# A change to a kernel

A Trainium2 kernel in raw Bass. Each change is traced through the code before it is run; then its result is given, and at the end why.

## The inputs

From the reference program:

~~~python
D_MODEL = 1024
BATCH = 1
SEQ = 256
DEPTH = 2
GRID_W = 64
CTX_LEN = 256
ROPE_BASE = 10000.0
EPS = 1e-6
N_MOD = 6
N_EVEN = (DEPTH + 1) // 2
N_ODD = DEPTH // 2
ATTN_BLK = 128
CONV_W = 4
CONV_PAD = (2, 1)
MLA_HEADS = 8
MLA_NOPE = 64
MLA_ROPE = 32
MLA_QK = MLA_NOPE + MLA_ROPE
MLA_V = 64
MLA_Q_RANK = 384
MLA_KV_RANK = 256
LRU_WIDTH = 512
LRU_BLOCKS = 8
LRU_BLOCK_DIM = LRU_WIDTH // LRU_BLOCKS
LRU_C = 8.0
AB_IN = MLA_Q_RANK + MLA_KV_RANK + MLA_ROPE + 2 * LRU_WIDTH
AB_OUT = MLA_HEADS * MLA_V + LRU_WIDTH
SWA_HEADS = 8
SWA_KV_HEADS = 2
SWA_HD = 64
WINDOW = 128
SSD_HEADS = 8
SSD_HD = 64
SSD_INNER = SSD_HEADS * SSD_HD
SSD_STATE = 128
SSD_GROUPS = 2
SSD_CHUNK = 128
SSD_CONV_DIM = SSD_INNER + 2 * SSD_GROUPS * SSD_STATE
CD_IN = SWA_HEADS * SWA_HD + 2 * SWA_KV_HEADS * SWA_HD + SSD_INNER + SSD_CONV_DIM + 2 * SSD_HEADS
CD_OUT = SWA_HEADS * SWA_HD + SSD_INNER
N_EXPERTS = 32
N_GROUPS = 4
EXPERTS_PER_GROUP = N_EXPERTS // N_GROUPS
TOP_K = 2
~~~

The reference program's inputs, by name, type and shape:

~~~text
x: float32 [1, 256, 1024]
c: float32 [1, 1024]
ctx: float32 [1, 256, 1024]
c_ctx: float32 [1024]
ada_w: float32 [2, 1024, 6144]
ada_b: float32 [2, 6144]
norm1_g: float32 [2, 1024]
norm2_g: float32 [2, 1024]
ab_w_in: float32 [1, 1024, 1696]
ab_w_out: float32 [1, 1024, 1024]
mla_q_norm_g: float32 [1, 384]
mla_w_q_up: float32 [1, 384, 768]
mla_kv_norm_g: float32 [1, 256]
mla_w_kv_up: float32 [1, 256, 1024]
mla_q_head_g: float32 [1, 96]
mla_k_head_g: float32 [1, 96]
lru_conv_w: float32 [1, 4, 512]
lru_conv_b: float32 [1, 512]
lru_w_a: float32 [1, 2, 8, 64, 64]
lru_b_a: float32 [1, 2, 512]
lru_w_x: float32 [1, 2, 8, 64, 64]
lru_b_x: float32 [1, 2, 512]
lru_lambda: float32 [1, 2, 512]
cd_w_in: float32 [1, 1024, 2320]
cd_w_out: float32 [1, 1024, 1024]
swa_q_head_g: float32 [1, 64]
swa_k_head_g: float32 [1, 64]
swa_sink: float32 [1, 8]
ssd_conv_w: float32 [1, 4, 1024]
ssd_conv_b: float32 [1, 1024]
ssd_a_log: float32 [1, 2, 8]
ssd_dt_bias: float32 [1, 2, 8]
ssd_d: float32 [1, 2, 8]
ssd_norm_g: float32 [1, 512]
router_w: float32 [1024, 32]
router_b: float32 [32]
moe_w_gate: float32 [2, 32, 1024, 512]
moe_w_up: float32 [2, 32, 1024, 512]
moe_w_down: float32 [2, 32, 512, 1024]
~~~

## The kernel

This version passes the check below. Parts that the changes do not touch are left out, as marked.

~~~python
import numpy as np
from contextlib import ExitStack
import concourse.bass as bass
from concourse import mybir
F32 = mybir.dt.float32
I32 = mybir.dt.int32
U32 = mybir.dt.uint32
ALU = mybir.AluOpType
ACT = mybir.ActivationFunctionType
AX = mybir.AxisListType
P = 128
D = 1024
KC = D // P
SEQ = 256
NT = 4
LT = SEQ // P
T = NT * P
NMOD = 6
EPS = 1e-6
BANK = 512
QR, KVR, RP = 384, 256, 32
NH, NOPE, QK, VD = 8, 64, 96, 64
# ... lines 23 to 27 left out
NE, NG, EPG, TOPK, DE = 32, 4, 8, 2, 512
MB = 32
MAXB = [(n * TOPK) // MB + NE for n in (2 * SEQ, SEQ)]
CB = P // MB
BIG = 1.0e30
class Chain:
    def __init__(self, engine, sem):
        self.engine, self.sem, self.n = engine, sem, 0
    def step(self, ins):
        self.n += 1
        ins.then_inc(self.sem, 1)
        self.engine.wait_ge(self.sem, self.n)
    def go(self, ins):
        self.n += 1
        ins.then_inc(self.sem, 1)
    def wait(self):
        self.engine.wait_ge(self.sem, self.n)
def cut(region, offset, *dims):
    n = int(np.prod(dims))
    flat = region[:, offset:offset + n]
    if len(dims) == 1:
        return flat
    names = "abcd"[:len(dims)]
    spec = f"p ({' '.join(names)}) -> p {' '.join(names)}"
    return flat.rearrange(spec, **{k: v for k, v in zip(names[1:], dims[1:])})
class Core:
    def __init__(self, nc, ctx, ins, outs):
        self.nc, self.ctx, self.i, self.o = nc, ctx, ins, outs
        self.n_sem, self.stage_sems = 0, []
        def sb(name, n, dt=F32, rows=P):
            return ctx.enter_context(nc.sbuf_tensor("sb_" + name, [rows, n], dt))
# ... lines 59 to 61 left out
        self.ht_flat = sb("ht", NT * D)
        self.scr = sb("scratch", 15360)
        self.x = cut(self.x_flat, 0, NT, D)
        self.h = cut(self.h_flat, 0, NT, D)
        self.ht = cut(self.ht_flat, 0, KC, T)
        self.ident = sb("ident", P)
        self.cols_ab = sb("cols_ab", 49)
        self.cols_cd = sb("cols_cd", 44)
        self.stat = sb("stat", 184)
        self.bound = sb("bound", 34, I32, 1)
        self.slot = sb("slot", 2 * NT, U32)
        self.wsel = sb("wsel", 2 * NT)
        self.ps = [ctx.enter_context(nc.psum_tensor(f"bank{b}", [P, BANK], F32)) for b in range(8)]
        self.mod = nc.dram_tensor("mod", [2, 2 * NMOD * D], F32).ap()
        self.sorted_out = nc.dram_tensor("sorted_out", [(MAXB[0] + 1) * MB, D], F32).ap()
# ... lines 77 to 88 left out
            def _(pool):
                self.nc.clear_and_free_semaphores(self.stage_sems)
        self.stage_sems = []
    def bank(self, b, *dims):
        return cut(self.ps[b], 0, *dims)
class Modulation:
# ... lines 95 to 102 left out
        self.bias = tables[:, 0:self.n * P]
# ... lines 104 to 107 left out
    def preset_tables(self, done):
        self.c.nc.gpsimd.memset(self.bias, 0.0).then_inc(done, 1)
        self.c.nc.gpsimd.memset(self.gain, 1.0).then_inc(done, 1)
    def spread_columns(self, done):
        step, v = self.c.dve_chain.step, self.c.nc.vector
# ... lines 113 to 116 left out
    def load_weights(self, engine, a, done):
        layer, ch = self.chunks[a]
# ... lines 119 to 122 left out
    def load_tables(self, engine, done):
        i, Q = self.c.i, self.Q
        for q in range(Q):
            at = 0
            for layer, lo, hi in self.segments:
                src = i["ada_b"][layer].rearrange("(ch q n) -> q ch n", q=Q, n=P)[q]
                engine.dma_start(self.rows_of(self.bias, q, at, at + hi - lo), src[lo:hi].partition_broadcast(2)).then_inc(done, 16)
                at += hi - lo
            for pair in range(len(self.scales) // 2):
                layer, ch = self.chunks[self.scales[2 * pair]]
# ... lines 133 to 141 left out
    def finish(self, a, bank, done):
        v = self.c.nc.vector
        part = self.bias[:, a * P:(a + 1) * P]
        last = v.tensor_tensor(part, self.c.ps[bank][:, 0:P], part, ALU.add)
# ... lines 146 to 150 left out
    def store(self, engine, done):
        for q in range(self.Q):
            at = 0
            for layer, lo, hi in self.segments:
                dst = self.c.mod[:, layer * NMOD * D:(layer + 1) * NMOD * D].rearrange("s (ch q n) -> q s ch n", q=self.Q, n=P)[q]
                engine.dma_start(dst[:, lo:hi], self.rows_of(self.bias, q, at, at + hi - lo)).then_inc(done, 16)
                at += hi - lo
def first_stage(c, md):
# ... lines 159 to 173 left out
    streams = [(c.ident[:], i["ident"]), (c.x[:, 0:LT, :], i["x"].rearrange("b (t p) d -> p (b t) d", p=P)),
# ... lines 175 to 179 left out
    with nc.Block() as block:
        @block.sync
        def _(sp):
            sp.dma_start(cond[:, 0, :], i["c"].rearrange("b (p k) -> p (b k)", k=KC)).then_inc(cond_in, 16)
            sp.dma_start(cond[:, 1, :], i["c_ctx"].rearrange("(p k) -> p k", k=KC)).then_inc(cond_in, 16)
            for a in range(md.n):
                if a >= len(md.ring):
                    sp.wait_ge(product, a - len(md.ring) + 1)
                md.load_weights(sp, a, w_in[a])
            sp.wait_ge(row_done, md.n)
            md.store(sp, stored)
            sp.wait_ge(stored, 16 * md.Q * len(md.segments))
        @block.gpsimd
        def _(pool):
            md.preset_tables(preset)
        @block.scalar
        def _(act):
            act.wait_ge(cond_in, 32)
            nc.scalar.activation(md.silu[:, :, :], cond[:, :, :], ACT.Silu).then_inc(cond_ready, 1)
            act.wait_ge(preset, 2)
            md.load_tables(act, tables_in)
            for dst, src in vectors + streams:
                act.dma_start(dst, src).then_inc(loaded, 16)
            act.wait_ge(tables_in, 16 * md.n_loads)
            act.wait_ge(loaded, n_setup)
        @block.tensor
        def _(pe):
            pe.wait_ge(columns, 1)
            for a in range(md.n):
                pe.wait_ge(w_in[a], 16)
                md.product(a, a).then_inc(product, 1)
            pe.wait_ge(loaded, n_setup)
            nc.tensor.transpose(c.ps[4][:, 0:49], ab, c.ident[0:49, 0:49])
            nc.tensor.transpose(c.ps[4][:, 64:108], cd, c.ident[0:44, 0:44]).then_inc(rows_t, 1)
        @block.vector
        def _(dve):
            dve.wait_ge(cond_ready, 1)
            md.spread_columns(columns)
            dve.wait_ge(tables_in, 16 * md.n_loads)
            for a in range(md.n):
                dve.wait_ge(product, a + 1)
                md.finish(a, a, row_done)
            dve.wait_ge(rows_t, 1)
            c.dve_chain.step(nc.vector.tensor_copy(c.cols_ab[:], c.ps[4][:, 0:49]))
            c.dve_chain.step(nc.vector.tensor_copy(c.cols_cd[:], c.ps[4][:, 64:108]))
def mod_row(c, stream, layer, slot, n=1):
    at = (layer * NMOD + slot) * D
    return c.mod[stream, at:at + n * D].partition_broadcast(P)
def norm_stage(c, layer, half, tiles, prefetch=None, at=0):
    nc = c.nc
    streams = sorted({t // LT for t in tiles})
    gs = [cut(c.scr, at + s * 2 * D, 2, D) for s in range(2)]
    ss = c.stat[:, 0:NT]
    n = len(tiles)
    mod_in, sums, mean, root, h_ready, turned, ht_ready = (
        c.sem(x) for x in ("mod_in", "square_sums", "mean_ready", "root_ready", "h_ready", "h_turned", "ht_ready"))
    with nc.Block() as block:
        @block.sync
        def _(sp):
            for s in streams:
                sp.dma_start(gs[s].rearrange("p a b -> p (a b)"), mod_row(c, s, layer, 3 * half, 2)).then_inc(mod_in, 16)
            if prefetch:
                prefetch(sp)
        @block.scalar
        def _(act):
            for t in tiles:
                nc.scalar.activation(c.h[:, t, :], c.x[:, t, :], ACT.Square, accum_out=ss[:, t:t + 1]).then_inc(sums, 1)
            act.wait_ge(mean, 1)
            nc.scalar.activation(ss[:, 0:n], ss[:, 0:n], ACT.Sqrt).then_inc(root, 1)
            for t in tiles:
                act.wait_ge(turned, t + 1)
                for q in range(2):
                    b = 2 * (t % 2) + q
                    last = nc.scalar.activation(c.ht[:, 4 * q:4 * q + 4, t * P:(t + 1) * P], c.bank(b, 4, P), ACT.Copy)
                    last.then_inc(ht_ready, 1)
        @block.vector
        def _(dve):
            dve.wait_ge(sums, n)
            nc.vector.tensor_scalar(ss[:, 0:n], ss[:, 0:n], 1.0 / D, EPS, ALU.mult, ALU.add).then_inc(mean, 1)
            dve.wait_ge(root, 1)
            c.dve_chain.step(nc.vector.reciprocal(ss[:, 0:n], ss[:, 0:n]))
            dve.wait_ge(mod_in, 16 * len(streams))
            for t in tiles:
                g = gs[t // LT]
                c.dve_chain.step(nc.vector.scalar_tensor_tensor(c.h[:, t, :], c.x[:, t, :], ss[:, t:t + 1], g[:, 1, :],
                                                                ALU.mult, ALU.mult))
                nc.vector.tensor_tensor(c.h[:, t, :], c.h[:, t, :], g[:, 0, :], ALU.add).then_inc(h_ready, 1)
        @block.tensor
        def _(pe):
            for t in tiles:
                pe.wait_ge(h_ready, t + 1)
                if t >= 2:
                    pe.wait_ge(ht_ready, 2 * (t - 1))
                for k in range(KC):
                    b = 2 * (t % 2) + k // 4
                    last = nc.tensor.transpose(c.bank(b, 4, P)[:, k % 4, :], c.h[:, t, k::KC], c.ident[:])
                last.then_inc(turned, 1)
def load_chunk(c, sp, w_dram, w_in, chunk_of, ch):
    c0, n = chunk_of[ch]
    sp.dma_start(cut(c.ring[1], (ch % 3) * KC * BANK, KC, n),
                 w_dram.rearrange("o (p k) n -> p (o k) n", k=KC)[:, :, c0:c0 + n]).then_inc(w_in[ch % 3], 16)
def softplus_head(c, x, e):
    nc, step = c.nc, c.dve_chain.step
# ... lines 283 to 285 left out
    nc, step = c.nc, c.dve_chain.step
# ... lines 287 to 300 left out
    nc, step = c.nc, c.dve_chain.step
# ... lines 302 to 309 left out
def head_norm(c, w, g, sq, ss, heads, width, mean_ready, root_ready, n):
    nc, step = c.nc, c.dve_chain.step
    step(nc.vector.tensor_tensor(sq, w, w, ALU.mult))
    step(nc.vector.tensor_reduce(ss, sq, AX.X, ALU.add))
    nc.vector.tensor_scalar(ss, ss, 1.0 / width, EPS, ALU.mult, ALU.add).then_inc(mean_ready, 1)
# ... lines 315 to 319 left out
    nc, step = c.nc, c.dve_chain.step
# ... lines 321 to 346 left out
        self.sp = [c.scr[:, 15272 + 8 * j:15280 + 8 * j] for j in range(3)]
# ... lines 348 to 361 left out
def project_lru_stage(c, m, w_in):
    nc, i = c.nc, c.i
    S = c.sem
# ... lines 365 to 376 left out
        S(x) for x in ("log_a_ready", "tanh_ready", "a_ready", "root_in_ready", "root_ready", "lru_gate_gelu"))
# ... lines 378 to 386 left out
    with nc.Block() as block:
        @block.sync
        def _(sp):
            sp.wait_ge(zeroed, 1)
            for d in range(2):
                for g, name in enumerate(("lru_w_a", "lru_w_x")):
                    for half in range(2):
                        src = i[name][0, d].rearrange("(j two) r q -> two r j q", two=2)[half]
                        sp.dma_start(m.wg[64 * half:64 * half + 64, d, g, :, 64 * half:64 * half + 64], src).then_inc(gates_in, 16)
            sp.wait_ge(product, 4)
            load_chunk(c, sp, i["ab_w_in"], w_in, CHUNKS_AB, 3)
            sp.dma_start(m.wq, i["mla_w_q_up"].rearrange("o (k p) n -> p (o k) n", p=P)).then_inc(up_in, 16)
            sp.dma_start(m.wkv, i["mla_w_kv_up"].rearrange("o (k p) n -> p (o k) n", p=P)).then_inc(up_in, 16)
        @block.gpsimd
        def _(pool):
            nc.gpsimd.memset(c.scr[:, 11168:11168 + 2048], 0.0).then_inc(zeroed, 1)
            zero_pads(c, m.xrp, 4)
            pool.sem_inc(pads, 1)
        @block.tensor
        def _(pe):
# ... lines 407 to 420 left out
            def gate(n):
# ... lines 422 to 424 left out
                nc.tensor.matmul(c.ps[4 + n % 4][:], m.wg[:, d, g, j, :], m.xc[:, j, :], start=True, stop=True).then_inc(gate_product, 1)
# ... lines 426 to 437 left out
        def _(act):
            def copy_out(u):
                act.wait_ge(product, u + 1)
                nc.scalar.activation(units[u][2], source(u), ACT.Copy).then_inc(out_a, 1)
# ... lines 442 to 445 left out
            for n in range(16):
# ... lines 447 to 449 left out
                nc.scalar.activation(m.lru[d][g][:, j, :], c.ps[4 + n % 4][:], ACT.Sigmoid, bias=cb[:, col:col + 1]).then_inc(gated, 1)
            for d in range(2):
                a, _, th, _, _ = m.lru[d]
                act.wait_ge(log_a, 4 * (d + 1))
                nc.scalar.activation(th[:, :, :], a[:, :, :], ACT.Tanh, scale=-1.0).then_inc(th_ready, 1)
# ... lines 455 to 458 left out
            for d in range(2):
                b = m.lru[d][3]
                act.wait_ge(root_in, d + 1)
                nc.scalar.activation(b[:, :, :], b[:, :, :], ACT.Sqrt).then_inc(rooted, 1)
# ... lines 463 to 467 left out
        def _(dve):
            step, go, v = c.dve_chain.step, c.dve_chain.go, nc.vector
# ... lines 470 to 483 left out
            def scan(d):
# ... lines 485 to 488 left out
                for stream in (1, 0):
# ... lines 490 to 494 left out
                    c.dve_chain.wait()
# ... lines 496 to 528 left out
def mla_stage(c, m, md):
    nc, i = c.nc, c.i
    S = c.sem
    lat_sum, lat_mean, lat_root, lat_norm, lat_turned, cq_t, ckv_t = (
        S(x) for x in ("latent_sums", "latent_mean", "latent_root", "latent_normed", "latent_turned", "cq_turned_copied", "ckv_turned_copied"))
    up, up_out, mean_r, root_r, head_ready, head_turned, head_copied = (
        S(x) for x in ("up_product", "up_copied", "head_mean", "head_root", "head_ready", "head_turned", "head_t_copied"))
# ... lines 536 to 540 left out
    ss = c.stat[:, 8:16]
    rows = [w.rearrange("p (h f) -> p h f", h=NH) for w in m.work]
# ... lines 543 to 549 left out
    with nc.Block() as block:
# ... lines 551 to 563 left out
        def _(pool):
            md.preset_tables(preset)
            pool.wait_ge(preset, 2)
            md.load_tables(pool, tables_in)
# ... lines 568 to 614 left out
        def _(act):
            for t in range(NT):
                c.act_chain.step(nc.scalar.activation(m.junk, m.tm[:, t, 0:QR], ACT.Square, accum_out=lat[:, t:t + 1]))
                c.act_chain.step(nc.scalar.activation(m.junk[:, 0:KVR], m.tm[:, t, QR:QR + KVR], ACT.Square,
                                                      accum_out=lat[:, NT + t:NT + t + 1]))
            act.sem_inc(lat_sum, 1)
            act.wait_ge(lat_mean, 1)
            nc.scalar.activation(lat, lat, ACT.Sqrt).then_inc(lat_root, 1)
            for t in range(NT):
                act.wait_ge(lat_turned, t + 1)
                nc.scalar.activation(m.cqt[:, :, t * P:(t + 1) * P], c.bank(4 - 2 * (t % 2), 4, P)[:, 0:QR // P, :], ACT.Copy).then_inc(cq_t, 1)
# ... lines 626 to 640 left out
            def root(n):
                act.wait_ge(mean_r, n + 1)
                nc.scalar.activation(ss, ss, ACT.Sqrt).then_inc(root_r, 1)
# ... lines 644 to 659 left out
        def _(dve):
# ... lines 661 to 670 left out
            for t in range(NT):
                dve.wait_ge(lat_turned, t + 1)
                v.tensor_copy(m.ckvt[:, :, t * P:(t + 1) * P], c.bank(5 - 2 * (t % 2), 4, P)[:, 0:KVR // P, :]).then_inc(ckv_t, 1)
# ... lines 674 to 690 left out
def attention_stage(c, units, qt, kt, v_of, scale, dst_t, p, pt, width, sink=None, mask=None, sp_work=None, md=None):
    nc = c.nc
    n = len(units)
    scored, masked, nmax_r, exp_r, p_ready, turned, pt_ready, product, out_r = (
        c.sem(x) for x in ("scored", "masked", "negative_max", "exp_done", "probs_ready", "probs_turned", "probs_t_copied", "pv_product", "attn_copied"))
# ... lines 696 to 705 left out
    with nc.Block() as block:
# ... lines 707 to 724 left out
        def _(pool):
            if md:
                md.preset_tables(preset)
                pool.wait_ge(preset, 2)
                md.load_tables(pool, tables_in)
        @block.tensor
        def _(pe):
            def score(u):
# ... lines 733 to 735 left out
                nc.tensor.matmul(c.ps[u % 3][:, k0 * P:T], qt[0:width, h, t * P:(t + 1) * P], kt(h)[0:width, k0 * P:T],
                                 start=True, stop=True).then_inc(scored, 1)
# ... lines 738 to 748 left out
            for u in range(n):
# ... lines 750 to 756 left out
                last.then_inc(turned, 1)
# ... lines 758 to 769 left out
        def _(act):
            def exponential(u):
# ... lines 772 to 774 left out
                if u >= 3:
                    act.wait_ge(turned, u - 2)
                nc.scalar.activation(p[:, s, k0 * P:T], c.ps[s][:, k0 * P:T], ACT.Exp, bias=nm[s], scale=scale,
                                     accum_out=rs[s]).then_inc(exp_r, 1)
                if sink is not None:
                    nc.scalar.activation(es[s], nm[s], ACT.Exp, bias=sink[:, h:h + 1]).then_inc(den_r, 1)
            exponential(0)
            exponential(1)
            for u in range(n):
                act.wait_ge(turned, u + 1)
# ... lines 785 to 787 left out
                nc.scalar.activation(pt[:, u % 2, k0:NT, :], c.bank(3 + u % 2, 4, P)[:, k0:NT, :], ACT.Copy).then_inc(pt_ready, 1)
# ... lines 789 to 791 left out
        def _(dve):
            step = c.dve_chain.step
            def maximum(u):
                h, t, k0 = units[u]
                dve.wait_ge(scored, u + 1)
# ... lines 797 to 812 left out
            def copy_out(u):
# ... lines 814 to 816 left out
                nc.vector.tensor_copy(dst_t[r, h // 2, t * P:(t + 1) * P], c.ps[5 + u % 2][r, 0:P]).then_inc(out_r, 1)
# ... lines 818 to 821 left out
            for u in range(n):
                k0 = units[u][2]
                dve.wait_ge(exp_r, u + 1)
                den = rs[u % 3]
# ... lines 826 to 829 left out
                nc.vector.tensor_scalar(p[:, u % 3, k0 * P:T], p[:, u % 3, k0 * P:T], den, None, ALU.mult).then_inc(p_ready, 1)
# ... lines 831 to 840 left out
def output_stage(c, layer, tiles, wo, halves, free, sp_work=None, pool_work=None):
# ... lines 842 to 844 left out
    tmp = c.scr[:, free + 2 * D:free + 2 * D + BANK]
    streams = sorted({t // LT for t in tiles})
    units = [(t, q) for t in tiles for q in range(2)]
    with nc.Block() as block:
        @block.sync
        def _(sp):
            for s in streams:
                sp.dma_start(gates[s], mod_row(c, s, layer, 2)).then_inc(gate_in, 16)
            if sp_work:
                sp_work(sp)
        if pool_work:
            @block.gpsimd
            def _(pool):
                pool_work(pool)
        @block.tensor
        def _(pe):
            for u, (t, q) in enumerate(units):
                if u >= 4:
                    pe.wait_ge(taken, u - 3)
                for k in range(KC):
                    src = halves[k // 4][:, k % 4, t * P:(t + 1) * P]
                    last = nc.tensor.matmul(c.ps[u % 4][:], src, wo[:, k, q * BANK:(q + 1) * BANK], start=k == 0, stop=k == KC - 1)
                last.then_inc(product, 1)
        @block.vector
        def _(dve):
            dve.wait_ge(gate_in, 16 * len(streams))
            for u, (t, q) in enumerate(units):
                dve.wait_ge(product, u + 1)
                cols = slice(q * BANK, (q + 1) * BANK)
                c.dve_chain.step(nc.vector.tensor_tensor(tmp, c.ps[u % 4][:], gates[t // LT][:, cols], ALU.mult))
                c.dve_chain.step(nc.vector.tensor_tensor(c.x[:, t, cols], c.x[:, t, cols], tmp, ALU.add))
                dve.sem_inc(taken, 1)
RING = 3
YB = 4
class MoE:
    def __init__(self, c, layer):
        self.layer = layer
        self.nt = nt = NT if layer == 0 else LT
        self.small_in = c.sem("router_in")
        self.gu_in = [c.sem(f"gate_up_in{j}") for j in range(RING)]
        self.down_in = [c.sem(f"down_in{j}") for j in range(RING)]
        slots = (c.ring[0], c.ring[1], c.scr[:, 3072:])
        self.gu = [cut(s, 0, 2, KC, DE) for s in slots]
        self.down = [cut(s, 2 * KC * DE, DE // P, D) for s in slots]
        self.rw = cut(c.scr, 0, KC, NE)
        self.rb = c.scr[:, 256:288]
        self.count = c.scr[:, 288:320]
        self.before = cut(c.scr, 320, 2, P)
        o = 576
        n = NT * NE
        self.sc, self.bi, self.oh0, self.oh1, self.oh, self.rank, self.tmp = (cut(c.scr, o + j * n, NT, NE) for j in range(7))
        o += 7 * n
        self.top = cut(c.scr, o, NT, NG, 8)
        self.gs = cut(c.scr, o + 128, NT, 8)
        self.best = cut(c.scr, o + 160, NT, 8)
# ... lines 900 to 908 stand in the diff
        self.xt = cut(c.scr, 576, KC, MB)
        self.sg = c.scr[:, 832:832 + P]
        self.hm = c.scr[:, 960:960 + P]
        self.hmt = cut(c.scr, 1088, DE // P, MB)
# ... lines 913 to 956 stand in the diff
                for g in range(NG):
                    go(v.max(m.top[:, t, g, :], m.bi[:, t, g * EPG:(g + 1) * EPG]))
            wait()
            step(v.tensor_tensor(m.gs[:, 0:nt, 0:NG], m.top[:, 0:nt, :, 0], m.top[:, 0:nt, :, 1], ALU.add))
            for t in range(nt):
                go(v.max(m.best[:, t, :], m.gs[:, t, :]))
            wait()
            for t in range(nt):
                go(v.max_index(m.which[:, t, :], m.best[:, t, :], m.gs[:, t, :]))
            wait()
            step(v.tensor_copy(m.gsel[:, 0:nt, 0:1], m.which[:, 0:nt, 0:1]))
# ... lines 968 to 977 stand in the diff
            for t in range(nt):
# ... lines 979 to 1012 stand in the diff
        dst, src, done = m.down[j], c.i[name].rearrange("l e (p k) n -> l p e (k n)", k=DE // P), m.down_in[j]
    else:
        dst, src, done = m.gu[j][:, int(name == "moe_w_up")], c.i[name].rearrange("l e (p k) n -> l p e (k n)", k=KC), m.gu_in[j]
    sp.dma_start(dst.rearrange("p k n -> p (k n)"), src[m.layer][:, at, :].rearrange("p e n -> p (e n)")).then_inc(done, 16)
def load_gate_up(c, m, sp, e, j):
    load_matrix(c, m, sp, e, j, "moe_w_gate")
    load_matrix(c, m, sp, e, j, "moe_w_up")
def load_expert(c, m, sp, e, j):
    load_gate_up(c, m, sp, e, j)
    load_matrix(c, m, sp, e, j, "moe_w_down")
def load_router(c, m, sp):
    sp.dma_start(m.rw, c.i["router_w"].rearrange("(p k) e -> p k e", k=KC)).then_inc(m.small_in, 16)
    sp.dma_start(m.rb, c.i["router_b"].partition_broadcast(P)).then_inc(m.small_in, 16)
    sp.dma_start(m.count, c.i["count"]).then_inc(m.small_in, 16)
    sp.dma_start(m.before, c.i["before"].rearrange("p (a b) -> p a b", a=2)).then_inc(m.small_in, 16)
def experts_stage(c, m):
    nc, nt = c.nc, m.nt
    S = c.sem
    gathered, xt_ready, gu_product, silu_r, hm_ready, hmt_ready, y_product, y_copied = (
        S(x) for x in ("rows_gathered", "rows_turned", "gate_up_product", "silu_ready", "hidden_ready", "hidden_turned",
                       "down_product", "block_out_copied"))
    rest_stored = S("last_blocks_stored")
    y_stored = [S(f"block_out_stored{j}") for j in range(YB)]
    hits, picked, moved_on = S("slot_hits"), S("rows_picked"), S("slots_moved_on")
    all_stored, released = S("all_blocks_stored"), S("slot_part_free")
    last_block = MAXB[m.layer]
    FQ, DQ = DE // CB, D // CB
    ROUNDS = NE // RING
    def bound(engine, e, low, high):
        at = slice(e, e + 1) if isinstance(e, int) else bass.ds(e, 1)
        return engine.value_load(c.bound[0:1, at], min_val=low, max_val=high)
    def total(engine):
        return bound(engine, NE, NE, last_block)
    with nc.Block() as block:
        @block.sync
        def _(sp):
            def refill(e, j):
                end = bound(sp, e - (RING - 1), 1, last_block)
                sp.wait_ge(gu_product, end)
                sp.sem_inc(released, 1)
                load_gate_up(c, m, sp, e, j)
# ... lines 1054 to 1060 stand in the diff
            for e in range(ROUNDS * RING, NE):
                refill(e, e % RING)
        @block.tensor
        def _(pe):
            def gather():
                for t in range(nt):
                    for q in range(CB):
                        last = nc.tensor.matmul(c.ps[0][MB * q:MB * q + MB, 0:DQ], m.pick[:, t, :], c.h[:, t, q * DQ:(q + 1) * DQ],
                                                start=t == 0, stop=t == nt - 1)
                last.then_inc(gathered, 1)
            def expert(e, j, rounds):
                first = bound(pe, e, 0, last_block - 1)
                end = bound(pe, e + 1, 1, last_block)
                with pe.Fori(first, end) as b:
                    pe.wait_ge(m.gu_in[j], rounds * 32 + 32)
                    pe.wait_ge(xt_ready, b + 1)
                    for k in range(KC):
                        for q in range(CB):
                            last = nc.tensor.matmul(c.bank(1, 2, FQ)[MB * q:MB * q + MB, :, :], m.xt[:, k, :],
                                                    m.gu[j][:, :, k, q * FQ:(q + 1) * FQ], start=k == 0, stop=k == KC - 1)
# ... lines 1081 to 1099 left out
        def _(act):
# ... lines 1101 to 1104 left out
            def block_out(b, j, stored, times):
                act.wait_ge(gu_product, b + 1)
                nc.scalar.activation(m.sg, c.ps[1][:, 0:FQ], ACT.Silu).then_inc(silu_r, 1)
# ... lines 1108 to 1113 left out
                act.dma_start(c.sorted_out[bass.ds(b * MB, MB), :], m.yb[j]).then_inc(stored, 16)
# ... lines 1115 to 1129 left out
        def _(dve):
            v = nc.vector
            def pick(n):
                v.tensor_tensor(m.hit, m.count.unsqueeze(1).unsqueeze(1).to_broadcast([P, 2, nt, MB]),
                                m.cur.unsqueeze(3).to_broadcast([P, 2, nt, MB]), ALU.is_equal).then_inc(hits, 1)
                dve.wait_ge(hits, n + 1)
                v.tensor_tensor(m.pick, m.hit[:, 0], m.hit[:, 1], ALU.add).then_inc(picked, 1)
                v.tensor_scalar(m.cur, m.cur, float(-MB), None, ALU.add).then_inc(moved_on, 1)
                dve.wait_ge(moved_on, n + 1)
            def turn_rows():
                v.transpose(m.xt, c.bank(0, MB, KC).rearrange("p j k -> p k j")).then_inc(xt_ready, 1)
# ... lines 1141 to 1144 left out
            with dve.Fori(0, total(dve)) as b:
                dve.wait_ge(silu_r, b + 1)
                v.tensor_tensor(m.hm, m.sg, c.ps[1][:, FQ:2 * FQ], ALU.mult).then_inc(hm_ready, 1)
# ... lines 1148 to 1152 left out
def combine_stage(c, m, layer, tiles, out=None):
    nc = c.nc
    gate_in, gathered, added = c.sem("moe_gate_in"), [c.sem(f"rows_gathered{t}") for t in tiles], c.sem("rows_added")
    stored = c.sem("out_stored")
    streams = sorted({t // LT for t in tiles})
    with nc.Block() as block:
        @block.sync
        def _(sp):
            for s in streams:
                sp.dma_start(m.gate[:, s, :], mod_row(c, s, layer, 5)).then_inc(gate_in, 16)
            if out is not None:
                for t in tiles:
                    sp.wait_ge(added, t + 1)
                    sp.dma_start(out[0, t * P:(t + 1) * P, :], c.x[:, t, :]).then_inc(stored, 16)
                sp.wait_ge(stored, 16 * len(tiles))
        @block.gpsimd
        def _(pool):
            for t in tiles:
                for k in range(TOPK):
                    pool.indirect_dma_start(m.pair[:, t, k, :], None, c.sorted_out,
                                            bass.IndirectOffsetOnAxis(ap=c.slot[:, k * NT + t:k * NT + t + 1], axis=0)
                                            ).then_inc(gathered[t], 16)
        @block.vector
        def _(dve):
            step = c.dve_chain.step
            dve.wait_ge(gate_in, 16 * len(streams))
            for t in tiles:
                dve.wait_ge(gathered[t], 32)
                y0, y1 = m.pair[:, t, 0, :], m.pair[:, t, 1, :]
                step(nc.vector.tensor_scalar(y0, y0, c.wsel[:, t:t + 1], None, ALU.mult))
                step(nc.vector.scalar_tensor_tensor(y0, y1, c.wsel[:, NT + t:NT + t + 1], y0, ALU.mult, ALU.add))
# ... lines 1184 to 1194 stand in the diff
SH = 8
SI = SH * HD
SWA = NH * HD
class MixerCD:
    def __init__(self, c):
        self.q = cut(c.scr, 0, LT, SWA)
        self.kv = cut(c.scr, 1024, NT, 2 * KVH * HD)
        self.z = cut(c.scr, 2048, LT, SI)
        self.dt = cut(c.scr, 3072, NT, 2 * SH)
        self.xbp = cut(c.scr, 3200, 8, 2, SEQ + 4)
        self.qt = cut(c.scr, 7360, NH, SEQ)
        self.kt = cut(c.scr, 9408, KVH, T)
        self.y_t = cut(c.scr, 10432, 4, SEQ)
        self.tri = cut(c.scr, 11456, 4, 2 * P)
        self.y = cut(c.scr, 12480, LT, SI)
        o = 13504
        self.qg, self.kg = c.scr[:, o:o + HD], c.scr[:, o + HD:o + 2 * HD]
        self.rope_flat = c.scr[:, o + 128:o + 256]
        self.rope = cut(c.scr, o + 128, 2, LT, 2, HD // 4)
        self.sink = c.scr[:, o + 256:o + 264]
        self.alog, self.bias = c.scr[:, o + 272:o + 288], c.scr[:, o + 288:o + 304]
# ... lines 1216 to 1220 left out
        self.sp = [cut(c.scr, o + 128 + 64 * j, NT, 2 * SH) for j in range(3)]
# ... lines 1222 to 1232 left out
def project_ssd_stage(c, m, w_in):
    nc, i = c.nc, c.i
    S = c.sem
# ... lines 1236 to 1245 left out
        S(x) for x in ("xs_turned", "xs_copied", "cumulated", "cb_product", "cb_masked", "row_broadcast", "exponent_ready", "decay_ready",
                       "mixer_ready", "head_done", "y_done"))
    y_mean, y_root, y_normed, y_turned, yt_copied, y_sq = (
        S(x) for x in ("y_mean", "y_root", "y_normed", "y_turned", "y_t_copied", "y_squares"))
    ss = c.stat[:, 8:10]
# ... lines 1251 to 1261 left out
    with nc.Block() as block:
        @block.sync
        def _(sp):
            sp.dma_start(m.bias, i["ssd_dt_bias"].rearrange("o d h -> o (d h)")[0].partition_broadcast(P)).then_inc(steps_in, 16)
# ... lines 1266 to 1277 left out
        def _(pool):
            zero_pads(c, m.xbp, 8)
            pool.sem_inc(pads, 1)
        @block.tensor
        def _(pe):
# ... lines 1283 to 1364 left out
            pe.wait_ge(y_normed, LT)
# ... lines 1366 to 1370 left out
        def _(act):
# ... lines 1372 to 1378 left out
            def copy_input(s):
                act.wait_ge(xs_turned, s + 1)
                nc.scalar.activation(m.xs[:, s, :], c.ps[6 + s % 2][:], ACT.Copy).then_inc(xs_copied, 1)
# ... lines 1382 to 1401 left out
            for t in lat_tiles:
                act.wait_ge(y_done, t + 1)
                nc.scalar.activation(m.work[:, t, :], m.y[:, t, :], ACT.Square, accum_out=ss[:, t:t + 1]).then_inc(y_sq, 1)
            act.wait_ge(y_mean, 1)
            nc.scalar.activation(ss, ss, ACT.Sqrt).then_inc(y_root, 1)
            for t in lat_tiles:
                act.wait_ge(y_turned, t + 1)
                nc.scalar.activation(m.y_t[:, :, t * P:(t + 1) * P], c.bank(1 + t, 4, P), ACT.Copy).then_inc(yt_copied, 1)
        @block.vector
        def _(dve):
            step, v = c.dve_chain.step, nc.vector
            for u in range(NT):
                dve.wait_ge(product, u + 1)
                v.tensor_copy(units[u][2], c.ps[bank_of(u)][:, 0:2 * SH]).then_inc(out_v, 1)
# ... lines 1416 to 1448 left out
            c.dve_chain.wait()
# ... lines 1450 to 1475 left out
            dve.wait_ge(y_sq, LT)
            v.tensor_scalar(ss, ss, 1.0 / SI, EPS, ALU.mult, ALU.add).then_inc(y_mean, 1)
            dve.wait_ge(y_root, 1)
            step(v.reciprocal(ss, ss))
            for t in lat_tiles:
                v.scalar_tensor_tensor(m.y[:, t, :], m.y[:, t, :], ss[:, t:t + 1], m.ng, ALU.mult, ALU.mult).then_inc(y_normed, 1)
def swa_heads_stage(c, m, sp_work):
    nc = c.nc
    S = c.sem
    mean_r, root_r, ready, turned, copied = (S(x) for x in ("head_mean", "head_root", "head_ready", "head_turned", "head_t_copied"))
# ... lines 1486 to 1488 left out
    ss = c.stat[:, 16:16 + first[-1]]
# ... lines 1490 to 1492 left out
    with nc.Block() as block:
        @block.sync
        def _(sp):
            sp_work(sp)
        @block.tensor
        def _(pe):
            for n, (w, _, _, heads, _, _) in enumerate(units):
                pe.wait_ge(ready, n + 1)
                if n >= 2:
                    pe.wait_ge(copied, n - 1)
                for h in range(heads):
                    b = 2 * (n % 2) + h // 4
                    last = nc.tensor.transpose(c.bank(b, 4, P)[0:HD, h % 4, :], w[:, h * HD:(h + 1) * HD], c.ident[:])
                last.then_inc(turned, 1)
        @block.scalar
        def _(act):
            act.wait_ge(mean_r, 1)
            nc.scalar.activation(ss, ss, ACT.Sqrt).then_inc(root_r, 1)
            for n, (_, _, _, heads, dst, t) in enumerate(units):
                act.wait_ge(turned, n + 1)
                for q in range((heads + 3) // 4):
                    k = min(4, heads)
                    last = nc.scalar.activation(dst[0:HD, 4 * q:4 * q + k, t * P:(t + 1) * P], c.bank(2 * (n % 2) + q, 4, P)[0:HD, 0:k, :], ACT.Copy)
                    c.act_chain.step(last)
                act.sem_inc(copied, 1)
        @block.vector
        def _(dve):
# ... lines 1520 to 1525 left out
            v.tensor_scalar(ss, ss, 1.0 / HD, EPS, ALU.mult, ALU.add).then_inc(mean_r, 1)
# ... lines 1527 to 1536 left out
def program(nc, ins, outs):
    with ExitStack() as ctx:
# ... lines 1539 to 1542 left out
        last = Modulation(c, [(1, 6, Modulation.CH)], [(c.ring[0], j * KC * BANK) for j in range(3)],
                          c.ring[1][:, 8192:9216], c.ring[1][:, 9216:10240])
# ... lines 1545 to 1558 left out
        def clear_spare_blocks(pool):
            none, rows = c.h_flat[:, 3072:3072 + D], c.sorted_out.shape[0]
# ... lines 1561 to 1598 left out
def shape_constants():
# ... lines 1600 to 1614 left out
    count = np.broadcast_to(np.arange(NE, dtype=f), (P, NE))
# ... lines 1616 to 1619 left out
def kernel(**inputs):
# ... lines 1621 to 1625 left out
    ins = {k[3:]: nc.dram_tensor(k, v.shape, mybir.dt.from_np(v.dtype), kind="ExternalInput").ap() for k, v in arrays.items()}
# ... lines 1627 to 1629 left out
~~~

## The check

Each version is built for the chip and then run in the instruction-level simulator with its race detector on. The run must end, and the outputs must be finite and agree with the reference within bounds. A version can fail by a data race, a semaphore race, a deadlock, NaN or inf, wrong values, a read of memory that it has not written, or a refusal by the build. The simulator fills memory that was never written with NaN and refuses most reads of bytes that still belong to an earlier tile.

## Change 1, to the kernel above

~~~diff
--- before.py
+++ after.py
@@ -900,9 +900,19 @@
         self.which = c.scr[:, o + 192:o + 224].bitcast(U32).rearrange("p (t e) -> p t e", e=8)
         self.gsel = cut(c.scr, o + 224, NT, 2)
         self.gmask = cut(c.scr, o + 232, NT, NG)
-        self.ssel = cut(c.scr, o + 248, 2, NT)
+        self.ssel = cut(c.scr, o + 248, 2, NT)[:, :, 0:nt]
         self.cnt, self.nb, self.incl, self.zero = (c.scr[:, o + 264 + 32 * j:o + 296 + 32 * j] for j in range(4))
-        self.den = c.scr[:, o + 392:o + 396]
+        self.den = c.scr[:, o + 392:o + 392 + nt]
+        self.diag = cut(c.scr, 576, NT, P)
+        self.chosen = cut(c.scr, 576 + 2 * n, 2, NT, NE)[:, :, 0:nt, :]
+        self.modcol = cut(c.scr, 1868, 2, 2, KC)
+        self.stack = c.scr[:, 1900:1932]
+        self.steps = c.scr[:, 1932:1932 + nt * P // MB]
+        self.eps = c.scr[:, 1948:1949]
+        self.part = c.scr[:, 2448:2448 + T]
+        self.pairs = cut(c.scr, 2448, 2, nt, NE)
+        self.over = cut(c.scr, 2448, NE, nt * P // MB)
+        self.rows = [cut(c.scr, 15360 - 4 * D + s * 2 * D, 2, D) for s in range(2)]
         self.cur = cut(c.scr, 2048, 2, nt)
         self.hit = cut(c.scr, 2064, 2, nt, MB)
         self.pick = cut(c.scr, 2320, nt, MB)
@@ -913,44 +923,112 @@
         self.yb = [c.ht_flat[0:MB, j * D:(j + 1) * D] for j in range(YB)]
         self.pair = cut(c.scr, 4096, NT, 2, D)
         self.gate = cut(c.scr, 0, 2, D)
-def route_stage(c, m, layer, tiles, sp_work):
-    nc = c.nc
-    nt = len(tiles)
+def front_stage(c, m, tiles):
+    nc, nt = c.nc, m.nt
     S = c.sem
-    logits, scored, chosen, ranked = (S(x) for x in ("router_logits", "router_scores", "experts_chosen", "ranks"))
-    oh = (m.oh0, m.oh1)
+    cols_in, rows_in, eps_set, means, roots, scaled, turned, ht_ready, h_ready = (
+        S(x) for x in ("mod_columns_in", "mod_rows_in", "eps_set", "square_means", "roots_ready", "roots_spread", "x_turned", "ht_ready", "h_ready"))
+    part_logits, part_copied, logits, scored, chosen, ranked, stacked = (
+        S(x) for x in ("part_logits", "part_copied", "router_logits", "router_scores", "experts_chosen", "ranks", "ident_stacked"))
+    streams = range(nt // LT)
+    ss = c.stat[:, 0:NT]
+    W = LT * P
     def spread(ap, n):
         return ap.unsqueeze(len(ap.shape)).to_broadcast([*ap.shape, n])
     with nc.Block() as block:
         @block.sync
         def _(sp):
-            sp_work(sp)
+            at = (m.layer * NMOD + 3) * D
+            for s in streams:
+                sp.dma_start(m.modcol[:, s], c.mod[s, at:at + 2 * D].rearrange("(a p k) -> p a k", a=2, k=KC)).then_inc(cols_in, 16)
+            load_router(c, m, sp)
+            for s in streams:
+                sp.dma_start(m.rows[s].rearrange("p a b -> p (a b)"), mod_row(c, s, m.layer, 3, 2)).then_inc(rows_in, 16)
+            load_expert(c, m, sp, 1, 1)
+            load_gate_up(c, m, sp, 2, 2)
+            sp.wait_ge(h_ready, nt)
+            load_matrix(c, m, sp, 2, 2, "moe_w_down")
+        @block.scalar
+        def _(act):
+            for s in streams:
+                for t in range(s * LT, (s + 1) * LT):
+                    nc.scalar.activation(c.h[:, t, :], c.x[:, t, :], ACT.Square, scale=D ** -0.5, accum_out=ss[:, t:t + 1]).then_inc(means, 1)
+                if s == 0:
+                    act.wait_ge(eps_set, 1)
+                act.wait_ge(means, (s + 1) * LT)
+                of_stream = ss[:, s * LT:(s + 1) * LT]
+                nc.scalar.activation(of_stream, of_stream, ACT.Sqrt, bias=m.eps).then_inc(roots, 1)
+            act.wait_ge(cols_in, 16 * len(streams))
+            for s in streams:
+                for b in range(4):
+                    act.wait_ge(turned, 4 * s + b + 1)
+                    for k in (2 * b, 2 * b + 1):
+                        last = nc.scalar.activation(c.ht[:, k, s * W:(s + 1) * W], c.bank(4 + b, 2, W)[:, k % 2, :], ACT.Identity,
+                                                    bias=m.modcol[:, s, 0, k:k + 1], scale=m.modcol[:, s, 1, k:k + 1])
+                    last.then_inc(ht_ready, 1)
+            for s in streams:
+                act.wait_ge(part_logits, s + 1)
+                nc.scalar.activation(m.part[:, s * W:(s + 1) * W], c.ps[0][:, s * W:(s + 1) * W], ACT.Copy).then_inc(part_copied, 1)
+            act.wait_ge(logits, 1)
+            nc.scalar.activation(m.sc[:, 0:nt, :], c.bank(1, 16, NE)[:, 0:nt, :], ACT.Sigmoid).then_inc(scored, 1)
         @block.tensor
         def _(pe):
+            for s in streams:
+                for b in range(4):
+                    if s > 0:
+                        pe.wait_ge(ht_ready, 4 * (s - 1) + b + 1)
+                    for t in range(s * LT, (s + 1) * LT):
+                        pe.wait_ge(scaled, t + 1)
+                        for k in (2 * b, 2 * b + 1):
+                            last = nc.tensor.matmul(c.bank(4 + b, 2, LT, P)[:, k % 2, t % LT, :], c.x[:, t, k::KC], m.diag[:, t, :],
+                                                    start=True, stop=True)
+                    last.then_inc(turned, 1)
             pe.wait_ge(m.small_in, 64)
-            for t in range(nt):
-                for k in range(KC):
-                    last = nc.tensor.matmul(c.bank(0, 16, NE)[:, t, :], c.ht[:, k, t * P:(t + 1) * P], m.rw[:, k, :],
-                                            start=k == 0, stop=k == KC - 1)
+            for s in streams:
+                pe.wait_ge(ht_ready, 4 * s + 4)
+                for i in range(KC // CB):
+                    for q in range(CB):
+                        k = q * (KC // CB) + i
+                        last = nc.tensor.matmul(c.ps[0][MB * q:MB * q + MB, s * W:(s + 1) * W], m.rw[:, k, :], c.ht[:, k, s * W:(s + 1) * W],
+                                                start=i == 0, stop=i == KC // CB - 1)
+                last.then_inc(part_logits, 1)
+            pe.wait_ge(stacked, 1)
+            for s in streams:
+                pe.wait_ge(part_copied, s + 1)
+                for t in range(s * LT, (s + 1) * LT):
+                    last = nc.tensor.matmul(c.bank(1, 16, NE)[:, t, :], m.part[:, t * P:(t + 1) * P], m.stack, start=True, stop=True)
             last.then_inc(logits, 1)
+            rank, prior, every = c.bank(2, 16, NE), m.before[:, 0, :], m.before[:, 1, :]
             pe.wait_ge(chosen, 1)
-            for t in range(nt):
-                for s in range(t + 1):
-                    nc.tensor.matmul(c.bank(1, 16, NE)[:, t, :], m.before[:, int(s < t), :], m.oh[:, s, :],
-                                     start=s == 0, stop=s == t)
-            for s in range(nt):
-                last = nc.tensor.matmul(c.bank(1, 16, NE)[:, nt, :], m.before[:, 1, :], m.oh[:, s, :], start=s == 0, stop=s == nt - 1)
+            nc.tensor.matmul(rank[:, 1:nt + 1, :], every, m.oh[:, 0:1, :].to_broadcast([P, nt, NE]), start=True, stop=False)
+            nc.tensor.matmul(rank[:, 0, :], prior, m.oh[:, 0, :], start=True, stop=True)
+            nc.tensor.matmul(rank[:, 1:nt, :], prior, m.oh[:, 1:nt, :], start=False, stop=False)
+            for t in range(1, nt):
+                last = nc.tensor.matmul(rank[:, t + 1:nt + 1, :], every, m.oh[:, t:t + 1, :].to_broadcast([P, nt - t, NE]),
+                                        start=False, stop=t == nt - 1)
             last.then_inc(ranked, 1)
-        @block.scalar
-        def _(act):
-            act.wait_ge(logits, 1)
-            nc.scalar.activation(m.sc[:, 0:nt, :], c.bank(0, 16, NE)[:, 0:nt, :], ACT.Sigmoid).then_inc(scored, 1)
         @block.vector
         def _(dve):
             step, go, wait, v = c.dve_chain.step, c.dve_chain.go, c.dve_chain.wait, nc.vector
-            step(v.memset(m.gs[:, :, :], -BIG))
-            step(v.memset(m.zero, 0.0))
+            v.memset(m.eps, EPS).then_inc(eps_set, 1)
+            v.tensor_reduce(m.stack, c.ident[:].rearrange("p (q e) -> p e q", e=MB), AX.X, ALU.add).then_inc(stacked, 1)
+            for s in streams:
+                of_stream = ss[:, s * LT:(s + 1) * LT]
+                dve.wait_ge(roots, s + 1)
+                step(v.reciprocal(of_stream, of_stream))
+                for t in range(s * LT, (s + 1) * LT):
+                    v.tensor_scalar(m.diag[:, t, :], c.ident[:], ss[:, t:t + 1], None, ALU.mult).then_inc(scaled, 1)
+            dve.wait_ge(rows_in, 16 * len(streams))
+            for t in tiles:
+                g = m.rows[t // LT]
+                step(v.scalar_tensor_tensor(c.h[:, t, :], c.x[:, t, :], ss[:, t:t + 1], g[:, 1, :], ALU.mult, ALU.mult))
+                v.tensor_tensor(c.h[:, t, :], c.h[:, t, :], g[:, 0, :], ALU.add).then_inc(h_ready, 1)
             dve.wait_ge(m.small_in, 64)
+            go(v.memset(m.gs[:, :, :], -BIG))
+            go(v.memset(m.zero, 0.0))
+            go(v.tensor_scalar(m.steps, m.count[:, 0:nt * P // MB], float(MB), None, ALU.mult))
+            wait()
+            step(v.memset(m.steps[:, 0:1], -1.0))
             dve.wait_ge(scored, 1)
             step(v.tensor_tensor(m.bi[:, 0:nt, :], m.sc[:, 0:nt, :], m.rb.unsqueeze(1).to_broadcast([P, nt, NE]), ALU.add))
             for t in range(nt):
@@ -968,10 +1046,8 @@
             step(v.tensor_tensor(m.gmask[:, 0:nt, :], m.count[:, 0:NG].unsqueeze(1).to_broadcast([P, nt, NG]),
                                  m.gsel[:, 0:nt, 0:1].to_broadcast([P, nt, NG]), ALU.is_equal))
             step(v.tensor_scalar(m.gmask[:, 0:nt, :], m.gmask[:, 0:nt, :], -1.0, BIG, ALU.add, ALU.mult))
-            for t in range(nt):
-                go(v.tensor_tensor(m.bi[:, t, :].rearrange("p (g e) -> p g e", g=NG), m.bi[:, t, :].rearrange("p (g e) -> p g e", g=NG),
-                                   spread(m.gmask[:, t, :], EPG), ALU.add))
-            wait()
+            by_group = m.bi[:, 0:nt, :].rearrange("p t (g e) -> p t g e", g=NG)
+            step(v.tensor_tensor(by_group, by_group, spread(m.gmask[:, 0:nt, :], EPG), ALU.add))
             for t in range(nt):
                 go(v.max(m.best[:, t, :], m.bi[:, t, :]))
             wait()
@@ -979,34 +1055,30 @@
                 go(v.max_index(m.which[:, t, :], m.best[:, t, :], m.bi[:, t, :]))
             wait()
             step(v.tensor_copy(m.gsel[:, 0:nt, :], m.which[:, 0:nt, 0:2]))
-            for k in range(TOPK):
-                go(v.tensor_tensor(oh[k][:, 0:nt, :], m.count.unsqueeze(1).to_broadcast([P, nt, NE]),
-                                     m.gsel[:, 0:nt, k:k + 1].to_broadcast([P, nt, NE]), ALU.is_equal))
-            wait()
-            v.tensor_tensor(m.oh[:, 0:nt, :], m.oh0[:, 0:nt, :], m.oh1[:, 0:nt, :], ALU.add).then_inc(chosen, 1)
-            for k in range(TOPK):
-                step(v.tensor_tensor(m.tmp[:, 0:nt, :], oh[k][:, 0:nt, :], m.sc[:, 0:nt, :], ALU.mult))
-                step(v.tensor_reduce(m.ssel[:, k, 0:nt], m.tmp[:, 0:nt, :], AX.X, ALU.add))
-            step(v.tensor_tensor(m.den[:, 0:nt], m.ssel[:, 0, 0:nt], m.ssel[:, 1, 0:nt], ALU.add))
-            step(v.reciprocal(m.den[:, 0:nt], m.den[:, 0:nt]))
-            for k in range(TOPK):
-                step(v.tensor_tensor(c.wsel[:, k * NT:k * NT + nt], m.ssel[:, k, 0:nt], m.den[:, 0:nt], ALU.mult))
+            step(v.tensor_tensor(m.chosen, m.count.unsqueeze(1).unsqueeze(1).to_broadcast([P, TOPK, nt, NE]),
+                                 spread(m.gsel[:, 0:nt, :].rearrange("p t k -> p k t"), NE), ALU.is_equal))
+            v.tensor_tensor(m.oh[:, 0:nt, :], m.chosen[:, 0], m.chosen[:, 1], ALU.add).then_inc(chosen, 1)
+            step(v.tensor_tensor(m.pairs, m.chosen, m.sc[:, 0:nt, :].unsqueeze(1).to_broadcast([P, TOPK, nt, NE]), ALU.mult))
+            step(v.tensor_reduce(m.ssel, m.pairs, AX.X, ALU.add))
+            step(v.tensor_tensor(m.den, m.ssel[:, 0, :], m.ssel[:, 1, :], ALU.add))
+            step(v.reciprocal(m.den, m.den))
+            step(v.tensor_tensor(c.wsel[:].rearrange("p (k t) -> p k t", k=TOPK)[:, :, 0:nt], m.ssel,
+                                 m.den.unsqueeze(1).to_broadcast([P, TOPK, nt]), ALU.mult))
+            rank = c.bank(2, 16, NE)
             dve.wait_ge(ranked, 1)
-            step(v.tensor_copy(m.cnt, c.bank(1, 16, NE)[:, nt, :]))
-            step(v.tensor_scalar(m.nb, m.cnt, float(MB), 1.0, ALU.is_gt, ALU.add))
-            for j in range(2, nt * P // MB):
-                step(v.scalar_tensor_tensor(m.nb, m.cnt, float(MB * j), m.nb, ALU.is_gt, ALU.add))
+            step(v.tensor_copy(m.cnt, rank[:, nt, :]))
+            step(v.tensor_tensor(m.over, spread(m.cnt, nt * P // MB), m.steps.unsqueeze(1).to_broadcast([P, NE, nt * P // MB]), ALU.is_gt))
+            step(v.tensor_reduce(m.nb, m.over, AX.X, ALU.add))
             step(v.tensor_tensor_scan(m.incl, m.nb, m.zero, 0.0, ALU.add, ALU.add))
-            step(v.tensor_copy(c.bound[0:1, 0:1], m.zero[0:1, 0:1]))
-            step(v.tensor_copy(c.bound[0:1, 1:NE + 1], m.incl[0:1, :]))
-            step(v.tensor_scalar(c.bound[0:1, NE + 1:NE + 2], m.incl[0:1, NE - 1:NE], -1.0, None, ALU.add))
+            go(v.tensor_copy(c.bound[0:1, 0:1], m.zero[0:1, 0:1]))
+            go(v.tensor_copy(c.bound[0:1, 1:NE + 1], m.incl[0:1, :]))
+            go(v.tensor_scalar(c.bound[0:1, NE + 1:NE + 2], m.incl[0:1, NE - 1:NE], -1.0, None, ALU.add))
             step(v.tensor_tensor(m.nb, m.incl, m.nb, ALU.subtract))
             step(v.scalar_tensor_tensor(m.rank[:, 0:nt, :], m.nb.unsqueeze(1).to_broadcast([P, nt, NE]), float(MB),
-                                        c.bank(1, 16, NE)[:, 0:nt, :], ALU.mult, ALU.add))
-            for k in range(TOPK):
-                step(v.tensor_tensor(m.tmp[:, 0:nt, :], oh[k][:, 0:nt, :], m.rank[:, 0:nt, :], ALU.mult))
-                step(v.tensor_reduce(m.cur[:, k, :], m.tmp[:, 0:nt, :], AX.X, ALU.add))
-                step(v.tensor_copy(c.slot[:, k * NT:k * NT + nt], m.cur[:, k, :]))
+                                        rank[:, 0:nt, :], ALU.mult, ALU.add))
+            step(v.tensor_tensor(m.pairs, m.chosen, m.rank[:, 0:nt, :].unsqueeze(1).to_broadcast([P, TOPK, nt, NE]), ALU.mult))
+            step(v.tensor_reduce(m.cur, m.pairs, AX.X, ALU.add))
+            step(v.tensor_copy(c.slot[:].rearrange("p (k t) -> p k t", k=TOPK)[:, :, 0:nt], m.cur))
 def load_matrix(c, m, sp, e, j, name):
     at = slice(e, e + 1) if isinstance(e, int) else bass.ds(e, 1)
     if name == "moe_w_down":
@@ -1054,7 +1126,6 @@
                 sp.wait_ge(y_product, end)
                 sp.sem_inc(released, 1)
                 load_matrix(c, m, sp, e, j, "moe_w_down")
-            load_matrix(c, m, sp, 2, 2, "moe_w_down")
             with sp.Fori(1, ROUNDS) as r:
                 for j in range(RING):
                     refill(r * RING + j, j)
@@ -1184,11 +1255,7 @@
                 step(nc.vector.tensor_tensor(y0, y0, m.gate[:, t // LT, :], ALU.mult))
                 nc.vector.tensor_tensor(c.x[:, t, :], c.x[:, t, :], y0, ALU.add).then_inc(added, 1)
 def moe(c, m, tiles, out=None):
-    def ahead(sp):
-        load_router(c, m, sp)
-        load_expert(c, m, sp, 1, 1)
-    norm_stage(c, m.layer, 1, tiles, ahead, at=15360 - 4 * D)
-    route_stage(c, m, m.layer, tiles, lambda sp: load_gate_up(c, m, sp, 2, 2))
+    front_stage(c, m, tiles)
     experts_stage(c, m)
     combine_stage(c, m, m.layer, tiles, out)
 CHUNKS_CD = [(2304, 16), (1280, 512), (1792, 512), (0, 512), (512, 256), (768, 512)]
~~~

### Trace

1. The diff, in order.
- MoE views: `ssel`, `den` cut to nt. New in scr: `diag`, `chosen`, `modcol`, `stack`, `steps`, `eps`, `part`, `pairs`, `over`, `rows`.
- `front_stage` replaces `norm_stage` plus `route_stage`. SP: column and row modulation loads, router, experts 1 and 2. ACT: squares, roots, `ht`, `part`, sigmoid. PE: x times diagonal into banks 4 to 7, partial logits in bank 0, logits in bank 1, ranks in bank 2. DVE: diagonals, `h`, routing.
- Group mask, `chosen`, weights, counts and slots become whole-tensor operations. Three `bound` writes become `go`.
- `experts_stage` loses the matrix load of slot 2, now in `front_stage`. `moe` calls the new stage.

2. Layout, nt=4, n=128. sc 576-704, bi 704-832, oh0 832-960, oh1 960-1088, oh 1088-1216, rank 1216-1344. o=1472. `den` 1864-1868, `modcol` 1868-1900, `stack` 1900-1932, `steps` 1932-1948, `eps` 1948. `cur` 2048, `hit` 2064-2320, `pick` 2320-2448, `part` and `over` 2448-2960, and `pairs` 2448-2704. Slot 2 gate/up is 3072-11264 and its down part 11264-15360. `rows` is 11264-15360, `diag` 576-1088, `chosen` 832-1088. No view passes 15360.

3. Does the slot 2 down load overwrite `rows` too early? SP runs `sp.wait_ge(h_ready, nt)` first. DVE reads `g[:, 1, :]` in a stepped instruction and `g[:, 0, :]` in the one that increments `h_ready`. At 4 all reads have finished. `load_gate_up(c, m, sp, 2, 2)` ends at 11264. Closed.

4. Does `sc` overwrite a live `diag`? The sigmoid waits for `logits`, incremented by PE after every matmul that reads `diag`, and PE completes in program order. `bi` and `chosen` follow `scored`. `pairs` over `part`: `scored` follows `logits`, after the last read of `part`. Closed.

5. Norm. Squares use `scale=D ** -0.5`, so each accumulator is the mean square. ACT waits for means 2 and then 4, and for `eps_set` before reading `eps`. Sqrt gives roots 1 and 2. DVE waits for each, steps the reciprocal, and writes `diag` with `scaled` 1 to 4. The Square output in `c.h` precedes roots, so the later DVE write is ordered. `bias=m.eps` is a [P,1] operand, which the Trainium skill page "ScalarE: Activation LUTs" allows, as it does for scale. Closed.

6. Transposed x. `matmul(out, c.x[:, t, k::KC], m.diag[:, t, :])` gives channel 8m+k of token n times the reciprocal of its root. `modcol[p, a, k]` is loaded from a*1024+8p+k, the same channel order; a=0 is the added vector and a=1 the multiplier, as in `g[:, 0, :]` and `g[:, 1, :]`. Banks 4 to 7 each hold 2·2·128=512 columns. Stream 0, b=0: turned 1; stream 1, b=0 waits for ht_ready 1; the last, b=3, waits for 4 and makes turned 8. These matmuls each start and stop alone, so cleared bits lose nothing. ACT increments only after its second copy; its queue is strict FIFO. Closed on values and counts.

7. Partial logits. For i in 0..1 and q in 0..3, k=2q+i covers 0..7. Output is partitions 32q to 32q+32 of bank 0, columns 256s to 256s+256. The start at i=0 clears only quadrant q, so the four interleaved groups are independent. Stream 1 starts after stream 0 has stopped. `stack` is 1 where p%32==e, so bank 1 receives the sum of the four parts for each token. Values are right.

8. Is bank 0 guarded? After `part_logits` reaches 1, ACT may run `m.part[:, 0:256]` from `c.ps[0][:, 0:256]`. PE goes on to stream 1 after `pe.wait_ge(ht_ready, 8)` and writes `c.ps[0][..., 256:512]`. No `part_copied` wait stands before it; those waits come only in the logits loop. ACT issued increment 8 before its copy, so that wait does not order the copy either. The bytes are disjoint but the bank and quadrants are shared. The skill page "PSUM — Partial Sum Buffer" calls this a collision and asks for a guard by bank. This is a candidate for B in layer 0. Layer 1 has one stream and no overlap. Whether the detector counts disjoint columns is not shown by the code.

9. Ranks, nt=4, bank 2, in PE order.
- `nc.tensor.matmul(rank[:, 1:nt + 1, :], every, m.oh[:, 0:1, :].to_broadcast(...), start=True, stop=False)`: columns of slots 1 to 4 hold E·oh0, bits set.
- `nc.tensor.matmul(rank[:, 0, :], prior, m.oh[:, 0, :], start=True, stop=True)`: does it disturb slots 1 to 4? Its 32 columns are disjoint, but the same PSUM page says the start clears bits over the whole 2 KiB bank in the written quadrants. 128 output partitions write all four. Slots 1 to 4 keep E·oh0 as data with clear bits; only slot 0 is set.
- `matmul(rank[:, 1:nt, :], prior, m.oh[:, 1:nt, :], start=False)`: slots 1 to 3 have clear bits, so P·oh1, P·oh2, P·oh3 overwrite E·oh0.
- t=1: slots 2 and 3 add E·oh1. Slot 4 still has a clear bit, so E·oh1 overwrites E·oh0.
- t=2 adds to slots 3 and 4; t=3 adds to slot 4.
Final slot 1 is P·oh1 where E·oh0+P·oh1 is needed, and slot 4 is E·(oh1+oh2+oh3). Tile 0 is missing from every later rank and from the counts.

10. Does anything restore it? The later matmuls all have `start=False`, and no line adds oh0 again. DVE reads `m.cnt` from `rank[:, nt, :]` and ranks from `rank[:, 0:nt, :]`. The first token of tile 1 choosing an expert gets the slot of tile 0's first token for it. `pick` then sums two rows of `h` into one gathered row, and both tokens read the same expert output. With nt=2 slot 1 ends as P·oh1 and slot 2 as E·oh1, the same fault.

11. Does the short count hang or leave a range? `steps[:, 0:1]` is -1, so `nb` is at least 1 for every expert, and smaller counts only lower the total: NE at least, MAXB at most. Expert loops still run once or more. Results stay finite, since duplicated slots sum finite rows.

12. Remaining DVE places. `steps` holds -1, 32, 64 and so on; `nb` counts cnt above each, matching the old formula. Its three writers are joined by `wait()` before the -1 memset. The three `bound` writes read finished `zero` and `incl`, and the next `step` waits for all counts. `chosen` [P,2,4,32] against `gsel` permuted to [k,t] agrees. The added `h_ready`, `small_in` and `ranked` waits make no cycle. The removed slot 2 load is issued once, so `down_in[2]` still gets its 16.

13. Weighing. By the PSUM page, the cleared bits in bank 2 are certain on every schedule and in both layers, and lead to wrong routed rows. The unordered bank 0 access in step 8 comes earlier and would be B if disjoint columns of a bank are reported. The certain fault ranks first, so wrong values are forecast, with the bank conflict second.

Verdict before the run: it gives wrong values (chance of passing: 4 in 100).

### Result

The version failed with a data race.

~~~text
PsumBankConflict: PSUM bank conflict (core 0): PE WRITE(bank0) and the earlier Activation READ(bank0) both use PSUM bank 0, partitions 0-31, and nothing orders them: the earlier instruction is Activation instruction #215 and engine PE is only synchronized with Activation instructions through #214.
Prior Instruction I-3440 : ACT Activation wait:S[part_logits_112]>=1 out=[dt.float32@sb_scratch_set+2448:[[15360, 128], [1, 256]]] in=[dt.float32@bank0_set:[[512, 128], [1, 256]], 0, 1, 0] func=ActivationFunctionType.Copy  update:S[part_copied_113]++1
Current Instruction I-3510 :  PE Matmult wait:S[ht_ready_110]>=8 out=[dt.float32@bank0_set+256:[[512, 32], [1, 256]]] in=[dt.float32@sb_ht_set+256:[[4096, 128], [1, 256]], dt.float32@sb_scratch_set:[[15360, 128], [1, 32]]] start_tensor_calc=True stop_tensor_calc=False tile_size=(128, 32) tile_position=(0, 0) 
~~~

## Trying a fix

Step 8: PE's stream-1 write at bank 0 column 256, released by `ht_ready` 8, is unordered with Activation #215's read after `part_logits` 1; PE is synchronized only through #214. It needs `part_copied` 1. Step 9's bank 2 clear is the second fault; completing slot 0 first mends it.

~~~diff
--- before.py
+++ after.py
@@ -987,4 +987,6 @@
             for s in streams:
                 pe.wait_ge(ht_ready, 4 * s + 4)
+                if s > 0:
+                    pe.wait_ge(part_copied, s)
                 for i in range(KC // CB):
                     for q in range(CB):
@@ -1001,6 +1003,6 @@
             rank, prior, every = c.bank(2, 16, NE), m.before[:, 0, :], m.before[:, 1, :]
             pe.wait_ge(chosen, 1)
+            nc.tensor.matmul(rank[:, 0, :], prior, m.oh[:, 0, :], start=True, stop=True)
             nc.tensor.matmul(rank[:, 1:nt + 1, :], every, m.oh[:, 0:1, :].to_broadcast([P, nt, NE]), start=True, stop=False)
-            nc.tensor.matmul(rank[:, 0, :], prior, m.oh[:, 0, :], start=True, stop=True)
             nc.tensor.matmul(rank[:, 1:nt, :], prior, m.oh[:, 1:nt, :], start=False, stop=False)
             for t in range(1, nt):
~~~

The wait orders the first `part` copy before any stream-1 write to bank 0. That copy needs only `part_logits` 1, already issued, so no cycle forms. With the ranks swapped, the second start clears only the finished slot 0's bit; slots 1 to `nt` keep their bits and accumulate every term. The remaining risk is a fault further on, such as slots whose last matmul has `stop=False`. That risk is small beside two faults closed in full. Chance of passing: 86 in 100.

The patched version passed the check.

The run confirms the two edits together: the bank 0 report is gone and the outputs agree. The bank 2 swap was not run alone, so no run proves it needed, and the patched version was not run on a chip. The wait cures the race and gives up PE's stream 1 logits overlapping the stream 0 copy. "needs only `part_logits` 1" omits ACT's earlier queue, which PE's wait for 8 already covers.

## Why change 1 failed

The Trainium skill's page "PSUM — Partial Sum Buffer" decides: two engines may not use one bank and quadrant together, whatever the columns. It measures status 1004 and wrong data in colliding reads; overlap in time on a chip was not run. Previously `route_stage` read bank 0 only after `logits`, behind every write.

The trace in hindsight. Step 8 found the exact pair and the missing order, and rightly took from the skill page that this is a collision. It left open only whether the detector counts disjoint columns, and the message shows that it does: the reported read covers columns 0 to 255 and the reported write starts at column 256.

Step 13 then put the wrong values first as "certain". It gave too little weight to its own remark that the bank 0 access "comes earlier": the result is the bank 0 report, and no comparison of values is reported. The missing order is just as certain as the values fault: no printed wait between the copy and the write orders them in any schedule.

Steps 9 and 10 describe a second fault that agrees with the skill page's whole-bank rule; its effect was not run alone. The patched version does not have it.

Step 11 gives too short a reason for finite results. With tile 0 missing from the counts, a rank of tile 0 can pass its expert's counted blocks, and for the last expert it can point past the last block written. Whether such rows are finite depends on `clear_spare_blocks`, most of whose lines are left out.

Two phrases in step 12 are false. It calls the `small_in` and `ranked` waits added, but the diff shows them as unchanged lines. And `steps` does not have three writers before the `wait()`. The three `go` instructions there write `gs`, `zero` and `steps`, one each; the ordering before the -1 memset holds all the same.

To carry over. When a change lets two engines use one PSUM bank and quadrant, at disjoint columns too, check that the waits order the later access after the earlier one has completed; if they do not, rank that conflict ahead of a fault that shows only in the outputs.
